# A change to a kernel

A Trainium2 kernel in raw Bass. Each change is traced through the code before it is run; then its result is given, and at the end why.

## The inputs

From the reference program:

~~~python
D_MODEL = 1024
BATCH = 1
SEQ = 512
DEPTH = 1
PLE_DIM = 256
D_RG = D_MODEL // 2
RG_BLOCKS = 8
RG_BLOCK = D_RG // RG_BLOCKS
CONV_WIDTH = 4
RG_C = 8.0
D_HG = D_MODEL // 2
HG_HEAD_DIM = 128
HG_HEADS = D_HG // HG_HEAD_DIM
HG_CHUNK = 64
D_MIX = D_RG + D_HG
D_IN = 2 * D_RG + 4 * D_HG
EPS = 1e-6
DEPTH_2 = 4
CTX_LEN = 256
GRID_W = 64
N_MIXERS = 3
N_CONV_LAYERS = (DEPTH_2 + 2) // N_MIXERS
N_RWKV_LAYERS = (DEPTH_2 + 1) // N_MIXERS
N_ATTN_LAYERS = DEPTH_2 // N_MIXERS
CONV_WIDTH_2 = 31
RWKV_HEAD = 64
RWKV_HEADS = D_MODEL // RWKV_HEAD
DECAY_LORA = 64
ICLR_LORA = 64
ATTN_HEAD = 128
ATTN_Q_HEADS = D_MODEL // 64
ATTN_KV_HEADS = ATTN_Q_HEADS // 2
ATTN_GROUP = ATTN_Q_HEADS // ATTN_KV_HEADS
ATTN_QW = ATTN_Q_HEADS * ATTN_HEAD
ATTN_KVW = ATTN_KV_HEADS * ATTN_HEAD
Q_BLOCK = 128
ROPE_THETA = 10000.0
AXIS_DIM = ATTN_HEAD // 2
NORM_EPS = 1e-6
LN_EPS = 1e-5
GN_EPS = 64e-5
_drawn_inputs = setup_inputs
def setup_inputs(seed=0):
    out = dict(first_inputs(seed))
    for name, value in second_inputs(seed + 1).items():
        if name != "x":
            out[name + "_2"] = value
    return out
def setup_inputs(seed=0):
    import zlib
    import numpy as np
    out = dict(_drawn_inputs(seed))
    spreads = {}
    factors = {'conv_b': 2.735,
     'rg_ba': 8.0,
     'rg_bx': 6.442,
     'hg_lb': 8.0,
     'ple_norm_w': 2.824,
     'b_ple_gate': 2.79,
     'norm_g_2': 2.88,
     'conv_db_2': 4.808,
     'conv_ln_g_2': 5.447,
     'conv_ln_b_2': 6.332,
     'rwkv_w1_2': 8.0,
     'rwkv_w2_2': 8.0,
     'rwkv_a0_2': 3.354,
     'rwkv_a1_2': 2.955,
     'rwkv_a2_2': 2.873,
     'rwkv_ln_g_2': 8.0,
     'rwkv_ln_b_2': 8.0,
     'attn_q_g_2': 8.0,
     'attn_k_g_2': 8.0,
     'final_g_2': 2.864}
    for name, (base, spread) in spreads.items():
        noise = np.random.default_rng([zlib.crc32(name.encode()), seed]).standard_normal(out[name].shape)
        drawn = base * np.exp(spread * noise) if base else spread * noise
        out[name] = jnp.asarray(drawn.astype(out[name].dtype))
    for name, factor in factors.items():
        out[name] = (out[name] * factor).astype(out[name].dtype)
    return out
~~~

## The kernel

This version passes the check below. Parts that the changes do not touch are left out, as marked.

~~~python
from contextlib import ExitStack
import numpy as np
import concourse.bass as bass
from concourse import mybir
P = 128
D = 1024
DT = D // P
TX, TC = 512, 256
TT = TX + TC
CH = 64
NCX, NCC = TX // CH, TC // CH
NSTEP = NCX + NCC
# ... lines 13 to 28 left out
def vector_table():
# ... lines 30 to 36 left out
             ("final_g_2", 8)]
    table, at = {}, 0
    for name, n in sizes:
        table[name] = (at, n)
        at += n
    return table, at
# ... lines 43 to 49 stand in the diff
    out = np.zeros((P, NCONST), np.float32)
    i, j = np.arange(P)[:, None], np.arange(P)[None, :]
    def put(name, a):
        out[:, CT[name][0]:CT[name][0] + CT[name][1]] = a
    put("ident", i == j)
    put("ones", np.ones((P, P)))
# ... lines 56 to 64 stand in the diff
    put("wkv_mask", np.concatenate(w, 1))
    return out
def rope_tables():
    row = np.repeat(np.arange(TX // 64), 64).astype(np.float32)
    col = (np.arange(TX) % 64).astype(np.float32)
    inv = (1.0 / (np.float32(10000.0) ** (np.arange(0, 64, 2, dtype=np.float32) / np.float32(64)))).astype(np.float32)
    ang = np.concatenate([inv[:, None] * row[None]] * 2 + [inv[:, None] * col[None]] * 2, 0).astype(np.float32)
    return np.concatenate([np.cos(ang), np.sin(ang)], 1).astype(np.float32)
def weight_plan():
    plan, start = [], {}
    def stage(name, body, mod=None):
        start[name] = len(plan)
        for n, b in enumerate(body):
# ... lines 78 to 144 left out
class Chain:
    def __init__(self, sem):
        self.sem, self.n, self.base = sem, 0, 0
    def inc(self, ins):
        self.n += 1
        ins.then_inc(self.sem, 1)
    def wait(self, eng):
        eng.wait_ge(self.sem, self.base + self.n)
    def link(self, eng, ins):
        self.inc(ins)
        self.wait(eng)
def two_blocks(nc, xT, pT, ctxT, vectors, consts, rope, weights, outT):
# ... lines 157 to 165 left out
    with ctx:
# ... lines 167 to 169 left out
        CON = ap(sb("con", [P, NCONST]))
# ... lines 171 to 173 left out
        TINY = ap(sb("tiny", [P, 128]))
# ... lines 175 to 177 left out
        PS = ap(ctx.enter_context(nc.psum_tensor("ps", [P, 4096], F32)))
# ... lines 179 to 193 left out
        def C(name, k=0, n=None):
            a = CT[name][0] + k
            return CON[:, a:a + (CT[name][1] if n is None else n)]
# ... lines 197 to 217 left out
        def carve():
            at = [0]
            area, room = AREA["a"], AREA["room"]
            def take(*shape):
                n = int(np.prod(shape))
                a = area[:, at[0]:at[0] + n]
                at[0] += n
                assert at[0] <= room, (at[0], room)
                if len(shape) == 1:
                    return a
                names_ = "abcd"[:len(shape)]
                kw = {c: s for c, s in zip(names_, shape)}
                return a.rearrange(f"p ({' '.join(names_)}) -> p {' '.join(names_)}", **kw)
            return take
        def dlink(ins):
            dve_chain.link(nc.vector, ins)
# ... lines 234 to 237 left out
        def vtt(o, a, b, op=ALU.mult):
            return nc.vector.tensor_tensor(o, a, b, op)
# ... lines 240 to 245 left out
        def act(o, a, f, **kw):
            return nc.scalar.activation(o, a, f, **kw)
        def mm(o, l, r, start=True, stop=True):
            return nc.tensor.matmul(o, l, r, start=start, stop=stop)
# ... lines 250 to 268 left out
        def round_block(a, upto):
            while done["round"] < upto:
# ... lines 271 to 274 left out
                act(PARTS["W"][:, j % 2, 0, :], RINGT[:, s, :], ACT.Copy).then_inc(rounded, 1)
# ... lines 276 to 299 left out
        def split_tiles(src, width, limit, area=None):
            base = next_use("split", len(src))
            Hh, Hl = (PARTS["H"][:, e] for e in range(2)) if area is None else area
            with nc.Block() as block:
                @block.scalar
                def _(a):
                    for k, x_ in enumerate(src):
                        act(Hh[:, k, 0:width], x_[:, 0:width], ACT.Copy).then_inc(split_hi, 1)
# ... lines 308 to 322 left out
        EPSC = {}
        for n, e in enumerate((EPS, LN_EPS, GN_EPS, 1e-12)):
            EPSC[e] = TINY[:, n:n + 1]
        def norm_stats(src, width, ones_name, scale, eps, rstd, sq, psum):
            n = len(src)
            base = next_use("norm", n)
            with nc.Block() as block:
# ... lines 330 to 340 left out
                def _(pe):
                    for k in range(n):
                        pe.wait_ge(sq_ready, base + k + 1)
                        product(psum, C(ones_name), sq[k % 2], width, k == 0, k == n - 1).then_inc(sq_used, 1)
        def layer_input(layer, T_, width, sq, rst, limit, keep=None):
# ... lines 346 to 351 left out
            with nc.Block() as block:
# ... lines 353 to 365 left out
                def _(a_):
                    for n, (k, a, b, c) in enumerate(tiles):
                        a_.wait_ge(in_scaled, base + n + 1)
                        if keep is None:
                            act(Hh[:, k, a:b], T_[:, k, a:b], ACT.Identity, bias=MODL[:, layer, k, c:c + 1]).then_inc(in_hi, 1)
# ... lines 371 to 378 left out
        with nc.Block() as block:
            @block.sync
            def _(sp):
                sp.dma_start(VEC, vectors).then_inc(loads, 16)
                sp.dma_start(X[:, :, 0:TX], xT.rearrange("(k p) t -> p k t", p=P)).then_inc(loads, 16)
                sp.dma_start(CON, consts).then_inc(loads, 16)
# ... lines 385 to 396 left out
        with nc.Block() as block:
# ... lines 398 to 400 left out
            def _(v):
# ... lines 402 to 409 left out
                E_ = TINY[:, 56:60]
# ... lines 411 to 433 left out
        take = carve()
# ... lines 435 to 451 left out
        with nc.Block() as block:
# ... lines 453 to 456 left out
            def _(pe):
                for m in range(24):
                    if m >= 2:
                        pe.wait_ge(bank_free, m - 1)
                    bank = PS[:, (m % 2) * 512:(m % 2) * 512 + 512]
# ... lines 462 to 469 left out
                            last = nc.tensor.transpose(PS[:, o + t * P:o + t * P + P], RAW[:, m - 17, t * P:t * P + P], C("ident"))
# ... lines 471 to 482 left out
            def _(a):
                for m in range(24):
                    round_block(a, m + 3)
                    a.wait_ge(blocks_done, PSTART["in1"] + m + 1)
                    bank = PS[:, (m % 2) * 512:(m % 2) * 512 + 512]
# ... lines 488 to 492 left out
                    act(o, i_, ACT.Copy).then_inc(bank_free, 1)
        xc_ready = sem("xc_ready")
        gates_done, rg_done = sem("gates_done"), sem("rg_done")
        with nc.Block() as block:
# ... lines 497 to 511 left out
            def _(pe):
                s = R.take_direct(pe)
                for m in range(4):
                    pe.wait_ge(xc_ready, m + 1)
                    for g in range(2):
                        bank = 2 * (m % 2) + g
# ... lines 518 to 524 left out
            def _(a):
# ... lines 526 to 528 left out
                for m in range(4):
                    for g in range(2):
                        a.wait_ge(rg_done, 2 * m + g + 1)
                        bank = 2 * (m % 2) + g
                        act((RG, IG)[g][:, m, :], PS[:, bank * 512:bank * 512 + 512], ACT.Sigmoid,
                            bias=V(("rg_ba", "rg_bx")[g], m)).then_inc(gates_done, 1)
        tanh_ready, root_asked, root_ready = sem("tanh_ready"), sem("root_asked"), sem("root_ready")
        with nc.Block() as block:
# ... lines 537 to 545 left out
            def _(v):
                for m in range(4):
                    v.wait_ge(tanh_ready, m + 1)
                    dlink(vtt(RG[:, m, :], AG[:, m, :], AG[:, m, :]))
                    stt(TH[:, m, :], RG[:, m, :], 1.0, TH[:, m, :], ALU.add, ALU.mult).then_inc(root_asked, 1)
# ... lines 551 to 583 left out
        with nc.Block() as block:
# ... lines 585 to 592 left out
            def _(v):
                v.wait_ge(eb_ready, 2)
                dlink(nc.vector.tensor_copy(BL, b4[:, :, CH - 1:CH]))
                vtt(b4, BL.broadcast_to([P, 32, CH]), b4, ALU.subtract).then_inc(db_ready, 1)
# ... lines 597 to 603 left out
        with nc.Block() as block:
# ... lines 605 to 614 left out
                        last = nc.tensor.transpose(PS[:, o:o + P], KD[:, h, u * P:u * P + P], C("ident"))
# ... lines 616 to 623 left out
            def _(a):
                for h in range(4):
                    a.wait_ge(kt_done, h + 1)
                    o = 2048 + (h % 2) * 512
                    act(KT[:, h, :], PS[:, o:o + 512], ACT.Copy).then_inc(kt_read, 1)
# ... lines 629 to 667 left out
        with nc.Block() as block:
# ... lines 669 to 675 left out
            def _(pe):
                pe.wait_ge(osq_ready, 1)
                for h in range(4):
                    mm(PS[:, h * 512:h * 512 + 512], C("ones"), osq[:, h, :]).then_inc(osum, 1)
# ... lines 680 to 687 left out
        def plain_split(src, width):
            def high(a, base, base_low):
                for k, x_ in enumerate(src):
                    act(PARTS["H"][:, 0, k, 0:width], x_[:, 0:width], ACT.Copy).then_inc(split_hi, 1)
# ... lines 692 to 696 left out
        def add_products(stage, width, gate, ahead=2, split=None):
# ... lines 698 to 702 left out
            with nc.Block() as block:
# ... lines 704 to 723 left out
                def _(v):
                    if split:
                        split[1](v, base_hi, base_low)
                    for m in range(DT):
                        v.wait_ge(blocks_done, PSTART[stage] + m + 1)
                        for a, b, c in halves:
# ... lines 730 to 732 left out
                            else:
                                stt(X[:, m, a:b], p, gate(m, c), X[:, m, a:b], ALU.mult, ALU.add).then_inc(freed_add, 1)
        add_products("out1", TX, None)
        take = carve()
# ... lines 737 to 755 left out
        with nc.Block() as block:
# ... lines 757 to 781 left out
            def _(a):
                for m in range(DT):
                    round_block(a, PSTART["gate1"] + m + 3)
                    a.wait_ge(blocks_done, PSTART["gate1"] + m + 1)
                    act(GT[:, m, :], PS[:, (m % 2) * 512:(m % 2) * 512 + 512], ACT.Sigmoid, bias=V("b_ple_gate", m)).then_inc(g_read, 1)
# ... lines 787 to 801 left out
        def conv_layer(layer, j_, width, next_mod):
# ... lines 803 to 850 left out
            with nc.Block() as block:
# ... lines 852 to 864 left out
                def _(a):
                    for m in range(DT):
# ... lines 867 to 871 left out
                        act(sa[:, m % 2, 0:width], PS[:, 0:width], ACT.Copy).then_inc(a_read, 1)
# ... lines 873 to 888 left out
                def _(g):
                    plink(nc.gpsimd.memset(YP, 0.0))
                    for m in range(DT):
# ... lines 892 to 902 left out
                        for (a, b, c) in halves:
                            nc.gpsimd.tensor_tensor(YP[:, m % 2, yoff[c]:yoff[c] + b - a], sa[:, m % 2, a:b], sb_[:, m % 2, a:b], ALU.mult).then_inc(s_free, 1)
# ... lines 905 to 928 left out
            with nc.Block() as block:
# ... lines 930 to 935 left out
                def _(a):
                    a.wait_ge(z_summed, 1)
                    act(ME[:, 0:width], PS[:, 0:width], ACT.Copy, scale=1.0 / D).then_inc(centred, 1)
# ... lines 939 to 949 left out
            def silu_and_high(a, base, base_low):
                for k in range(DT + 1):
                    if k < DT:
                        a.wait_ge(scaled, k + 1)
                        act(Z[:, k, 0:width], Z[:, k, 0:width], ACT.Silu, scale=V("conv_ln_g_2", j_ * DT + k),
                            bias=V("conv_ln_b_2", j_ * DT + k)).then_inc(silued, 1)
                    if k >= 1:
                        a.wait_ge(gated_, k)
                        act(Hh[:, k - 1, 0:width], Z[:, k - 1, 0:width], ACT.Copy).then_inc(split_hi, 1)
# ... lines 959 to 971 left out
        take = carve()
# ... lines 973 to 997 left out
        with nc.Block() as block:
# ... lines 999 to 1002 left out
            def _(v):
                for n, (mu, _g) in enumerate(groups):
                    for k in range(DT):
                        for a, b, c in HALF:
                            stt(LF[:, k, a:b], XX[:, k, a:b], V("rwkv_mu_2", mu * DT + k),
                                HP[:, k, hoff[c]:hoff[c] + b - a], ALU.mult, ALU.add).then_inc(l_ready, 1)
# ... lines 1009 to 1042 left out
            def _(a):
                taken = PSTART["lora"]
                def split_input(e):
                    for k in range(DT):
# ... lines 1047 to 1051 left out
                        act(PARTS["H"][:, 0, k, :], LF[:, k, :], ACT.Copy).then_inc(hi_ready, 1)
                split_input(0)
                e = 1
                for n, (kind, q, m) in enumerate(seq):
# ... lines 1056 to 1063 left out
                    if kind == "lora":
                        act((TW, TA)[q], src, (ACT.Tanh, ACT.Copy)[q]).then_inc(ev, 1)
# ... lines 1066 to 1069 left out
                    if kind in "wa":
                        ins = act(STG[:, sl, :], src, ACT.Sigmoid, bias=V({"w": "rwkv_w0_2", "a": "rwkv_a0_2"}[kind], q * DT + m))
                        at = (4 if kind == "w" else 6) + q
                    else:
                        ins = act(STG[:, sl, :], src, ACT.Silu if kind == "g" else ACT.Copy)
                        at = q
                    ins.then_inc(ev, 1)
                    a.wait_ge(ev, n + 1)
                    a.dma_start(rwkv_dram[m, at], STG[:, sl, :]).then_inc(slot_stored[sl], 16)
# ... lines 1079 to 1082 left out
                    sp.wait_ge(slot_stored[sl], 16 * ((NO - 2) // 4))
                sp.dma_start(x_dram, X.rearrange("p k t -> p (k t)")).then_inc(stores, 16)
                sp.wait_ge(stores, 16)
            @block.vector
            def _(v):
                mod_finish(2)
# ... lines 1089 to 1095 stand in the diff
        AR = [take(NSTEP, 2, CH) for _ in range(2)]
        EBC = [take(NSTEP) for _ in range(2)]
        BK = take(NSTEP, 2, CH)
        VS = take(TT + 2 * CH)
        BON, BONV, GATE = take(TT), take(TT), take(TT)
        O2 = take(2, TT)
        KK, A_, B_, C_, D_, E_, F_ = (take(TT) for _ in range(7))
        OS = take(TT)
        ST = take(2, CH)
        RS = take(CH)
# ... lines 1106 to 1117 stand in the diff
                                     "a_laid", "a_turned", "dve_inv", "n_masked", "p_ready", "t_done", "t_copied", "up_done",
                                     "pt_added", "state_ready", "r_done", "r_added", "u_done", "u_low", "u_high",
                                     "s_done", "o_done", "o_copied")}
        q_sem = {n: sem(n) for n in ("dve_q", "ar_ready", "v_ready", "v_turned", "v_copied", "g_done", "g_masked", "bk_decayed",
                                     "av_done", "bk_turned", "bonus_done", "a_laid", "a_turned", "p_ready",
                                     "f_dve", "f_summed", "f_act", "bonus_read")}
        def chunk3(t):
            return t.rearrange("p (n t) -> p n t", t=CH)
        def bank(n, w=512):
            return PS[:, n * 512:n * 512 + w]
        HS = (slice(0, 64), slice(64, 128))
        def prep_vector(v, d, i):
            ch = Chain(m_sem["dve_prep"])
# ... lines 1131 to 1140 left out
            ch.link(v, nc.vector.tensor_tensor_scan(C_[:, ::o], CM, B_[:, ::o], 0.0, ALU.mult, ALU.add))
            yield
            vtt(B_, C_, B_, ALU.subtract).then_inc(m_sem["b_ready"], 1)
            yield
            ch.link(v, vts(A_, IN[:, 6 + d, :], PC[:, 1:2], PC[:, 5:6], ALU.mult, ALU.add))
            yield
            ch.link(v, vtt(A_, A_, IN[:, 1, :]))
            yield
            if d == 0:
                ch.link(v, nc.vector.tensor_copy(BON, A_))
            else:
                ch.link(v, vtt(BON, BON, A_, ALU.add))
                yield
# ... lines 1154 to 1171 stand in the diff
                act(F_, KK, ACT.Square).then_inc(m_sem["kk_squared"], 1)
# ... lines 1173 to 1181 stand in the diff
                yield
            else:
                yield
                yield
                yield
            a.wait_ge(m_sem["b_ready"], 1)
            act(E_, C_, ACT.Exp, scale=-1.0).then_inc(m_sem["exp_ready"], 1)
            yield
            act(F_, B_, ACT.Exp).then_inc(m_sem["exp_ready"], 1)
            yield
            act(D_, C_, ACT.Exp).then_inc(m_sem["exp_ready"], 1)
# ... lines 1193 to 1305 stand in the diff
        O_ = PS[:, 7 * 512:7 * 512 + CH]
        CHAIN_SLOTS = 3 * NSTEP
        def chain_tensor(pe, d):
            for st in range(NSTEP):
                u = chunk_of(d, st)
                S = ST[:, st % 2, :]
                pe.wait_ge(m_sem["state_ready"], st + 1)
                for h in range(2):
                    last = mm(R_[HS[h]], AR[d][HS[h], u, 0, :], S[HS[h]])
# ... lines 1315 to 1321 stand in the diff
                for h in range(2):
                    last = mm(S_[HS[h]], BKT[d][:, u, h, :], UV[d][:, u, h, :])
                last.then_inc(m_sem["s_done"], 1)
                if st >= 1:
                    pe.wait_ge(m_sem["o_copied"], st)
                for h in range(2):
                    rc = slice(64, 128) if h == 0 else slice(0, 64)
                    mm(O_[HS[h]], UV[d][:, u, h, :], GM[d][:, u, h, rc], True, False)
                    last = mm(O_[HS[h]], S[HS[h]], AR[d][HS[h], u, 1, :], False, True)
                last.then_inc(m_sem["o_done"], 1)
                yield
        def chain_vector(v, d):
            nc.vector.memset(ST[:, 0, :], 0.0).then_inc(m_sem["state_ready"], 1)
            for st in range(NSTEP):
                u = chunk_of(d, st)
                v.wait_ge(m_sem["r_done"], st + 1)
                vtt(RS, R_, AV[d][:, u, :], ALU.add).then_inc(m_sem["r_added"], 1)
                yield
                v.wait_ge(m_sem["u_done"], st + 1)
                nc.vector.tensor_copy(UV[d][0:64, u, 0, :], U_[0:64]).then_inc(m_sem["u_low"], 1)
# ... lines 1342 to 1346 left out
                stt(ST[:, (st + 1) % 2, :], ST[:, st % 2, :], EBC[d][:, u:u + 1], S_, ALU.mult, ALU.add).then_inc(m_sem["state_ready"], 1)
                yield
        def chain_scalar(a, d):
            for st in range(NSTEP):
                u = chunk_of(d, st)
                yield
                a.wait_ge(m_sem["u_done"], st + 1)
                act(UV[d][64:128, u, 1, :], U_[64:128], ACT.Copy).then_inc(m_sem["u_high"], 1)
                yield
                a.wait_ge(m_sem["o_done"], st + 1)
                act(O2[:, d, u * CH:u * CH + CH], O_, ACT.Copy).then_inc(m_sem["o_copied"], 1)
                yield
        def advance(gen):
            return next(gen, None) if gen is not None else None
        def interleave(inv, chain, prep, start=0):
            done = 0
            for t in range(INV_SLOTS if inv is not None else CHAIN_SLOTS):
                advance(inv)
# ... lines 1365 to 1371 stand in the diff
                    pass
        def long_block(inv_d, chain_d, prep_d, i, load):
            with nc.Block() as block:
                @block.sync
                def _(sp):
                    if load is not None:
# ... lines 1378 to 1380 left out
                def _(pe):
                    if inv_d is None and prep_d == 0:
                        kk_sums(pe)
                    interleave(None if inv_d is None else inv_tensor(pe, inv_d, prep_d == 0), None if chain_d is None else chain_tensor(pe, chain_d), None)
# ... lines 1385 to 1393 left out
                def _(gp):
                    for s in q_sem.values():
                        gp.sem_clear(s)
                    if inv_d is not None:
                        inv_pool(gp)
        def products_block(d):
            with nc.Block() as block:
                @block.vector
                def _(v):
                    ch = Chain(q_sem["dve_q"])
                    if d == 0:
                        nc.vector.tensor_copy(VS[:, CH:CH + TT], IN[:, 2, :]).then_inc(q_sem["v_ready"], 1)
                    vtt(AR[d][:, :, 1, :], chunk3(IN[:, 0, :]), chunk3(D_)).then_inc(q_sem["ar_ready"], 1)
                    stt(AR[d][:, :, 0, :], chunk3(KK), -1.0, chunk3(F_), ALU.mult, ALU.mult).then_inc(q_sem["ar_ready"], 1)
                    at = CH - 1 if d == 0 else 0
                    ch.link(v, nc.vector.tensor_copy(EBC[d].rearrange("p (n o) -> p n o", o=1), chunk3(D_)[:, :, at:at + 1]))
# ... lines 1410 to 1427 stand in the diff
                        nc.vector.tensor_copy(GATE, IN[:, 3, :])
                        nc.vector.tensor_copy(PCF, PC[:, 3:5])
                    v.wait_ge(q_sem["av_done"], 1)
                    nc.vector.tensor_copy(AV[d], chunk3(PS[:, 2048:2048 + TT]))
                @block.tensor
                def _(pe):
# ... lines 1434 to 1443 stand in the diff
                        for h in range(2):
                            if g == 2:
                                pe.wait_ge(q_sem["g_masked"], h + 1)
# ... lines 1447 to 1453 stand in the diff
                        product(PS[:, 3072:3072 + TT], C("ones64"), BON, TT, True, True).then_inc(q_sem["bonus_done"], 1)
                    pe.wait_ge(q_sem["g_masked"], 6)
                    for u in range(NSTEP):
# ... lines 1457 to 1474 stand in the diff
                    for h in range(2):
                        a.wait_ge(q_sem["v_turned"], h + 1)
                        act(UV[d][:, :, h, :], chunk3(PS[:, (4 + 2 * h) * 512:(4 + 2 * h) * 512 + TT]), ACT.Copy).then_inc(q_sem["v_copied"], 1)
                    for h in (1, 0):
                        a.wait_ge(q_sem["bk_turned"], 2 - h)
                        act(BKT[d][:, :, h, :], chunk3(PS[:, h * 1024:h * 1024 + TT]), ACT.Copy)
                @block.gpsimd
                def _(gp):
                    for s in m_sem.values():
                        gp.sem_clear(s)
                    for e in range(2):
                        gp.wait_ge(q_sem["a_laid"], e + 1)
                        nc.gpsimd.tensor_tensor(grp[e]["NT0"], grp[e]["AT"], maskb(1), ALU.mult)
        def readout_block(dst):
            SQ_, RT_ = A_, B_
            with nc.Block() as block:
                @block.vector
                def _(v):
                    ch = Chain(q_sem["f_dve"])
# ... lines 1494 to 1502 left out
                def _(pe):
                    pe.wait_ge(q_sem["f_dve"], 1)
                    product(PS[:, 0:TT], C("ones64"), OS, TT, True, True).then_inc(q_sem["f_summed"], 1)
                    pe.wait_ge(q_sem["f_act"], 1)
                    product(PS[:, 1024:1024 + TT], C("ones64"), SQ_, TT, True, True).then_inc(q_sem["f_summed"], 1)
                @block.scalar
                def _(a):
                    a.wait_ge(q_sem["f_dve"], 2)
                    act(SQ_, OS, ACT.Square).then_inc(q_sem["f_act"], 1)
                    a.wait_ge(q_sem["f_summed"], 2)
                    act(RT_, PS[:, 1024:1024 + TT], ACT.Ln, scale=1.0 / CH, bias=EPSC[GN_EPS]).then_inc(q_sem["f_act"], 1)
# ... lines 1514 to 1516 left out
                def _(sp):
                    sp.wait_ge(q_sem["f_dve"], 6)
                    sp.dma_start(dst, OS).then_inc(y_out, 16)
        with nc.Block() as block:
            @block.scalar
            def _(a):
# ... lines 1523 to 1532 stand in the diff
                sp.dma_start(rwkv_dram[DT], rwkv_dram[0]).then_inc(y_out, 16)
                sp.dma_start(IN, rwkv_dram[0].rearrange("q p t -> p q t")).then_inc(loaded, 16)
        long_block(None, None, 0, 0, None)
        products_block(0)
        long_block(0, None, 1, 0, None)
        products_block(1)
# ... lines 1539 to 1549 left out
        take = carve()
# ... lines 1551 to 1567 left out
        take = carve()
# ... lines 1569 to 1595 left out
                            last = nc.tensor.transpose(PS[:, 3072 + t * P:3072 + t * P + P], VF[:, kinds[n - 1][1] % 2, t * P:t * P + P], C("ident"))
# ... lines 1597 to 1632 left out
        take = carve()
# ... lines 1634 to 1641 left out
        with nc.Block() as block:
# ... lines 1643 to 1663 left out
            def _(pe):
                for n in range(NT_ + 1):
                    if n < NT_:
# ... lines 1667 to 1669 left out
                        product(PS[:, (n % 2) * 1024:(n % 2) * 1024 + tiles[n][1]], C("ones"), SQ_[n % 2], tiles[n][1], True, True).then_inc(summed, 1)
                    if n >= 1:
# ... lines 1672 to 1675 left out
                        mm(PS[:, 2048 + (m % 2) * 512:2048 + (m % 2) * 512 + 512], C("rot"), tiles[m][0][:, 0:TX]).then_inc(roped, 1)
            @block.vector
            def _(v):
                v.wait_ge(loads, 128)
                for n in range(NT_ + 1):
                    if n < NT_:
                        x_, w, g_ = tiles[n]
                        v.wait_ge(rst_, n + 1)
                        stt(x_[:, 0:w], x_[:, 0:w], g_, RS_[n % 2][:, 0:w]).then_inc(normed, 1)
# ... lines 1685 to 1698 left out
        with nc.Block() as block:
# ... lines 1700 to 1725 left out
                        last = nc.tensor.transpose(PS[:, 2048 + k * P:2048 + k * P + P], PR[:, n % 2, k * P:k * P + P], C("ident"))
# ... lines 1727 to 1730 left out
                        last = nc.tensor.transpose(PS[:, 2048 + k * P:2048 + k * P + P], PR[:, n % 2, k * P:k * P + P], C("ident"))
# ... lines 1732 to 1764 left out
            def _(a):
# ... lines 1766 to 1771 left out
                def turned(n):
# ... lines 1773 to 1776 left out
                    act(PTS[:, h % 2, 0:4, qb * P:qb * P + P], PS[:, 2048:2560].rearrange("p (k t) -> p k t", k=4), ACT.Copy).then_inc(cp0, 1)
# ... lines 1778 to 1791 left out
        with nc.Block() as block:
# ... lines 1793 to 1810 left out
            def _(v):
                v.wait_ge(loads, 144)
                for m in range(DT):
                    v.wait_ge(blocks_done, PSTART["attnout"] + 2 * m + 2)
                    stt(X[:, m, 0:TX], PS[:, (m % 2) * 512:(m % 2) * 512 + 512], MODL[:, 2, 16 + m, 0:1], X[:, m, 0:TX],
                        ALU.mult, ALU.add).then_inc(added, 1)
# ... lines 1817 to 1819 left out
        take = carve()
# ... lines 1821 to 1874 left out
~~~

## The check

Each version is built for the chip and then run in the instruction-level simulator with its race detector on. The run must end, and the outputs must be finite and agree with the reference within bounds. A version can fail by a data race, a semaphore race, a deadlock, NaN or inf, wrong values, a read of memory that it has not written, or a refusal by the build. The simulator fills memory that was never written with NaN and refuses most reads of bytes that still belong to an earlier tile. The race detector takes semaphore waits and drains, with what follows from them, as order. Queue order serves between TensorE's matmuls and transposes, except in the row-tile case below; on another engine it does not order a compute instruction's write after an earlier compute instruction's read, whatever the distance. It also counts as data races, when nothing orders them, two engines on one PSUM bank and 32-partition quadrant, reads included; two matmuls from different row tiles of one tiling mode into one bank and quadrant; and two Pool instructions in which different Q7 cores both read or both write the same 16 partitions, the cores being counted from each operand's start partition. A wait on an engine's compute instruction covers its earlier compute instructions. Most reads of SBUF or PSUM bytes last written under another tensor's name are refused, padding included.

## Change 1, to the kernel above

~~~diff
--- before.py
+++ after.py
@@ -43,7 +43,7 @@
 VT, NVEC = vector_table()
 CT, NCONST = {}, 0
 for _n, _w in (("ident", 128), ("ones", 128), ("ones64", 128), ("rot", 128),
-               ("gla_mask", 128), ("inv_mask", 6 * 128), ("wkv_mask", 2 * 256)):
+               ("gla_mask", 128), ("ident2", 64), ("inv_mask", 6 * 64), ("wkv_mask", 2 * 256)):
     CT[_n] = (NCONST, _w)
     NCONST += _w
 def constants():
@@ -56,9 +56,10 @@
     put("ones64", i // 64 == j // 64)
     put("rot", np.where((j % 64 < 32) & (i == j + 32), -1.0, 0) + np.where((j % 64 >= 32) & (i == j - 32), 1.0, 0))
     put("gla_mask", (i // CH == j // CH) & (i <= j))
-    m = [((i // (2 * b) == j // (2 * b)) & (i // b != j // b)) for b in (1, 2, 4, 8, 16, 32)]
+    s, t = i % 64, j % 64
+    put("ident2", (s == t)[:, :64])
+    m = [((s // (2 * b) == t // (2 * b)) & (s // b != t // b))[:, :64] for b in (1, 2, 4, 8, 16, 32)]
     put("inv_mask", np.concatenate(m, 1))
-    s, t = i % 64, j % 64
     w = []
     for strict, incl in ((s < t, s <= t), (s > t, s >= t)):
         w += [np.where(j < 64, strict, incl), np.where(j < 64, incl, strict)]
@@ -1089,7 +1090,7 @@
         memory("scan", False)
         take = carve()
         GM = [take(NSTEP, 2, P) for _ in range(2)]
-        TINV = [take(NSTEP, P) for _ in range(2)]
+        TINV = [take(NSTEP, CH) for _ in range(2)]
         BKT = [take(NSTEP, 2, CH) for _ in range(2)]
         UV = [take(NSTEP, 2, CH) for _ in range(2)]
         AV = [take(NSTEP, CH) for _ in range(2)]
@@ -1106,12 +1107,9 @@
         PC = take(6)
         PCF = take(2)
         IN = X.rearrange("p k t -> p (k t)").rearrange("p (q t) -> p q t", q=8)
-        GU = 3
-        grp = [{n: take(GU, P) for n in ("AT", "T1", "NT0", "NT1")} for _ in range(2)]
-        for g_ in grp:
-            g_["PQ"], g_["PT"] = [take(GU, P) for _ in range(2)], [take(GU, P) for _ in range(2)]
+        GU = NSTEP // 2
+        grp = [{n: take(GU, CH) for n in ("AT", "T1", "NT0", "NT1", "PQ", "PT")} for _ in range(2)]
         CM = take(TT)
-        NSUP = NSTEP // (2 * GU)
         NLV = 5
         loaded, y_out = sem("pair_loaded"), sem("y_out")
         m_sem = {n: sem(n) for n in ("dve_prep", "kk_ready", "kk_squared", "kk_summed", "kk_logged", "kk_root", "b_ready", "exp_ready",
@@ -1154,18 +1152,16 @@
                 ch.link(v, stt(BON, IN[:, 0, :], PC[:, 2:3], BON, ALU.mult, ALU.mult))
             yield
             v.wait_ge(m_sem["exp_ready"], 3)
-            for h in range(2):
-                ch.link(v, vtt(BK[HS[h], :, 1 - h, :], chunk3(A_)[HS[h]], chunk3(E_)[HS[h]]))
-                yield
+            ch.link(v, vtt(BK[:, :, 1, :], chunk3(A_), chunk3(E_)))
+            yield
             if d == 0:
                 v.wait_ge(m_sem["kk_root"], 1)
                 ch.link(v, vtt(KK, KK, OS))
                 yield
             ch.link(v, vtt(A_, KK, IN[:, 6 + d, :]))
             yield
-            for h in range(2):
-                ch.inc(vtt(BK[HS[h], :, h, :], chunk3(A_)[HS[h]], chunk3(E_)[HS[h]]))
-                yield
+            ch.inc(vtt(BK[:, :, 0, :], chunk3(A_), chunk3(E_)))
+            yield
         def prep_scalar(a, d):
             if d == 0:
                 a.wait_ge(m_sem["kk_ready"], 1)
@@ -1173,9 +1169,9 @@
                 yield
                 yield
                 yield
-                for n, (lo, hi) in enumerate(((0, 512), (512, TT))):
+                for n, (lo, hi, at) in enumerate(KK_PARTS):
                     a.wait_ge(m_sem["kk_summed"], n + 1)
-                    act(OS[:, lo:hi], bank(2 + 3 * n, hi - lo), ACT.Ln, bias=EPSC[1e-12]).then_inc(m_sem["kk_logged"], 1)
+                    act(OS[:, lo:hi], PS[:, at:at + hi - lo], ACT.Ln, bias=EPSC[1e-12]).then_inc(m_sem["kk_logged"], 1)
                 yield
                 a.wait_ge(m_sem["kk_logged"], 2)
                 act(OS, OS, ACT.Exp, scale=-0.5).then_inc(m_sem["kk_root"], 1)
@@ -1193,113 +1189,99 @@
             yield
         def kk_sums(pe):
             pe.wait_ge(m_sem["kk_squared"], 1)
-            mm(bank(2), C("ones64"), F_[:, 0:512]).then_inc(m_sem["kk_summed"], 1)
-            mm(bank(5, TT - 512), C("ones64"), F_[:, 512:TT]).then_inc(m_sem["kk_summed"], 1)
-        identb = C("ident").rearrange("p (o t) -> p o t", o=1).broadcast_to([P, GU, P])
+            for lo, hi, at in KK_PARTS:
+                mm(PS[:, at:at + hi - lo], C("ones64"), F_[:, lo:hi]).then_inc(m_sem["kk_summed"], 1)
+        identb = C("ident2").rearrange("p (o t) -> p o t", o=1).broadcast_to([P, GU, CH])
         def maskb(level):
-            return C("inv_mask", level * P, P).rearrange("p (o t) -> p o t", o=1).broadcast_to([P, GU, P])
+            return C("inv_mask", level * CH, CH).rearrange("p (o t) -> p o t", o=1).broadcast_to([P, GU, CH])
+        def idh(h):
+            return CON[HS[h], CT["ident"][0] + 64 * h:CT["ident"][0] + 64 * h + 64]
         def bank3(n):
-            return bank(n, GU * P).rearrange("p (q t) -> p q t", q=GU)
-        INV_SLOTS = NSUP * 4 * NLV
+            return bank(n, GU * CH).rearrange("p (q t) -> p q t", q=GU)
+        KK_PARTS = ((0, 320, 6 * 512 + 192), (320, TT, 7 * 512 + 64))
+        INV_SLOTS = 4 * NLV
         LOAD_SLOTS = 8
-        KK_LEVEL = 3
-        def lay_out(v, d, s, e, ch, sems, n):
+        KK_LEVEL = 2
+        def lay_out(v, d, e, ch, sems):
             g = grp[e]
-            us = slice(GU * (2 * s + e), GU * (2 * s + e) + GU)
-            ch.link(v, nc.vector.tensor_copy(g["AT"][0:64, :, 0:64], GM[d][0:64, us, 0, 0:64]))
-            nc.vector.tensor_copy(g["AT"][64:128, :, 64:128], GM[d][64:128, us, 1, 64:128]).then_inc(sems["a_laid"], 1)
-            v.wait_ge(sems["a_laid"], n)
-            ch.link(v, vtt(g["PT"][s % 2], g["AT"], maskb(0)))
-            ch.link(v, vtt(g["PT"][s % 2], g["PT"][s % 2], identb, ALU.add))
-        def turn(pe, e, into, sems, n):
-            pe.wait_ge(sems["a_laid"], n)
+            us = slice(GU * e, GU * e + GU)
+            ch.link(v, nc.vector.tensor_copy(g["AT"][0:64], GM[d][0:64, us, 0, 0:64]))
+            nc.vector.tensor_copy(g["AT"][64:128], GM[d][64:128, us, 1, 64:128]).then_inc(sems["a_laid"], 1)
+            v.wait_ge(sems["a_laid"], e + 1)
+            ch.link(v, vtt(g["PT"], g["AT"], maskb(0)))
+            ch.link(v, vtt(g["PT"], g["PT"], identb, ALU.add))
+        def turn(pe, e, into, sems):
+            pe.wait_ge(sems["a_laid"], e + 1)
             for q in range(GU):
-                last = nc.tensor.transpose(bank(into)[:, q * P:q * P + P], grp[e]["AT"][:, q, :], C("ident"))
+                for h in range(2):
+                    last = mm(bank(into)[HS[h], q * CH:q * CH + CH], grp[e]["AT"][HS[h], q, :], idh(h))
             last.then_inc(sems["a_turned"], 1)
-        def first_p(v, s, e, ch, source, sems, n):
-            v.wait_ge(sems["a_turned"], n)
-            PQ = grp[e]["PQ"][s % 2]
+        def first_p(v, e, ch, source, sems):
+            v.wait_ge(sems["a_turned"], e + 1)
+            PQ = grp[e]["PQ"]
             ch.link(v, vtt(PQ, bank3(source), maskb(0)))
             vtt(PQ, PQ, identb, ALU.add).then_inc(sems["p_ready"], 1)
-        def starts_next(s, lv):
-            return lv == NLV - 1 and s + 1 < NSUP
         def inv_tensor(pe, d, kk_beside):
-            for s in range(NSUP):
-                for lv in range(NLV):
-                    for e in range(2):
-                        g, n = grp[e], (s * NLV + lv) * 2 + e
-                        if n >= 2:
-                            pe.wait_ge(m_sem["n_masked"], n - 1)
-                            pe.wait_ge(m_sem["p_ready"], n - 1)
+            for lv in range(NLV):
+                for e in range(2):
+                    g, n = grp[e], lv * 2 + e
+                    if n >= 2:
+                        pe.wait_ge(m_sem["n_masked"], n - 1)
+                        pe.wait_ge(m_sem["p_ready"], n - 1)
+                    for q in range(GU):
+                        for h in range(2):
+                            last = mm(bank(3 * e)[HS[h], q * CH:q * CH + CH], g[f"NT{lv % 2}"][HS[h], q, :], g["PQ"][HS[h], q, :])
+                    last.then_inc(m_sem["t_done"], 1)
+                    if kk_beside and lv == KK_LEVEL and e == 1:
+                        kk_sums(pe)
+                    yield
+                for e in range(2):
+                    g, n = grp[e], lv * 2 + e
+                    pe.wait_ge(m_sem["t_copied"], n + 1)
+                    if lv > 0:
+                        pe.wait_ge(m_sem["pt_added"], 2 * (lv - 1) + e + 1)
+                    for q in range(GU):
+                        for h in range(2):
+                            last = mm(bank(3 * e + 1)[HS[h], q * CH:q * CH + CH], g["T1"][HS[h], q, :], g["PT"][HS[h], q, :])
+                    if lv < NLV - 1:
                         for q in range(GU):
-                            last = mm(bank(3 * e)[:, q * P:q * P + P], g[f"NT{(s * NLV + lv) % 2}"][:, q, :], g["PQ"][s % 2][:, q, :])
-                        last.then_inc(m_sem["t_done"], 1)
-                        if kk_beside and s == 0 and lv == KK_LEVEL and e == 1:
-                            kk_sums(pe)
-                        yield
-                    for e in range(2):
-                        g, n = grp[e], (s * NLV + lv) * 2 + e
-                        if starts_next(s, lv):
-                            turn(pe, e, 3 * e + 2, m_sem, 2 * s + e + 1)
-                        pe.wait_ge(m_sem["t_copied"], n + 1)
-                        if lv > 0:
-                            pe.wait_ge(m_sem["pt_added"], 2 * (s * (NLV - 1) + lv - 1) + e + 1)
-                        if kk_beside and s == 0 and lv == KK_LEVEL:
-                            pe.wait_ge(m_sem["kk_logged"], e + 1)
-                        for q in range(GU):
-                            last = mm(bank(3 * e + 1)[:, q * P:q * P + P], g["T1"][:, q, :], g["PT"][s % 2][:, q, :])
-                        if lv < NLV - 1:
-                            for q in range(GU):
-                                last = mm(bank(3 * e + 2)[:, q * P:q * P + P], g["PT"][s % 2][:, q, :], g["T1"][:, q, :])
-                        last.then_inc(m_sem["up_done"], 1)
-                        yield
+                            for h in range(2):
+                                last = mm(bank(3 * e + 2)[HS[h], q * CH:q * CH + CH], g["PT"][HS[h], q, :], g["T1"][HS[h], q, :])
+                    last.then_inc(m_sem["up_done"], 1)
+                    yield
         def inv_pool(gp):
-            for s in range(NSUP):
-                for lv in range(NLV):
-                    for e in range(2):
-                        g, n = grp[e], (s * NLV + lv) * 2 + e
-                        if n < 2:
-                            continue
-                        if lv == 0:
-                            gp.wait_ge(m_sem["a_laid"], 2 * (s - 1) + e + 1)
-                        if n >= 4:
-                            gp.wait_ge(m_sem["t_done"], n - 3)
-                        nc.gpsimd.tensor_tensor(g[f"NT{(s * NLV + lv) % 2}"], g["AT"], maskb(lv + 1), ALU.mult).then_inc(m_sem["n_masked"], 1)
+            for lv in range(1, NLV):
+                for e in range(2):
+                    g, n = grp[e], lv * 2 + e
+                    if n >= 4:
+                        gp.wait_ge(m_sem["t_done"], n - 3)
+                    nc.gpsimd.tensor_tensor(g[f"NT{lv % 2}"], g["AT"], maskb(lv + 1), ALU.mult).then_inc(m_sem["n_masked"], 1)
         def inv_scalar(a):
-            for s in range(NSUP):
-                for lv in range(NLV):
-                    for e in range(2):
-                        n = (s * NLV + lv) * 2 + e
-                        a.wait_ge(m_sem["t_done"], n + 1)
-                        act(grp[e]["T1"], bank3(3 * e), ACT.Copy).then_inc(m_sem["t_copied"], 1)
-                        yield
+            for lv in range(NLV):
+                for e in range(2):
+                    n = lv * 2 + e
+                    a.wait_ge(m_sem["t_done"], n + 1)
+                    act(grp[e]["T1"], bank3(3 * e), ACT.Copy).then_inc(m_sem["t_copied"], 1)
                     yield
-                    yield
+                yield
+                yield
         def inv_vector(v, d):
             ch = Chain(m_sem["dve_inv"])
-            for s in range(NSUP):
-                for lv in range(NLV):
-                    for e in range(2):
-                        if starts_next(s, lv):
-                            if e == 0:
-                                v.wait_ge(m_sem["n_masked"], (s + 1) * 2 * NLV - 2)
-                            lay_out(v, d, s + 1, e, ch, m_sem, 2 * s + e + 1)
-                        yield
-                    for e in range(2):
-                        g, n = grp[e], (s * NLV + lv) * 2 + e
-                        PQ, PT = g["PQ"][s % 2], g["PT"][s % 2]
-                        v.wait_ge(m_sem["up_done"], n + 1)
-                        if lv > 0:
-                            v.wait_ge(m_sem["pt_added"], 2 * (s * (NLV - 1) + lv - 1) + e + 1)
-                        if lv == NLV - 1:
-                            u0 = GU * (2 * s + e)
-                            ch.inc(vtt(TINV[d][:, u0:u0 + GU, :], bank3(3 * e + 1), PT, ALU.add))
-                        else:
-                            vtt(PQ, bank3(3 * e + 2), PQ, ALU.add).then_inc(m_sem["p_ready"], 1)
-                            vtt(PT, bank3(3 * e + 1), PT, ALU.add).then_inc(m_sem["pt_added"], 1)
-                        if starts_next(s, lv):
-                            first_p(v, s + 1, e, ch, 3 * e + 2, m_sem, 2 * s + e + 1)
-                        yield
+            for lv in range(NLV):
+                yield
+                yield
+                for e in range(2):
+                    g, n = grp[e], lv * 2 + e
+                    PQ, PT = g["PQ"], g["PT"]
+                    v.wait_ge(m_sem["up_done"], n + 1)
+                    if lv > 0:
+                        v.wait_ge(m_sem["pt_added"], 2 * (lv - 1) + e + 1)
+                    if lv == NLV - 1:
+                        ch.inc(vtt(TINV[d][:, GU * e:GU * e + GU, :], bank3(3 * e + 1), PT, ALU.add))
+                    else:
+                        vtt(PQ, bank3(3 * e + 2), PQ, ALU.add).then_inc(m_sem["p_ready"], 1)
+                        vtt(PT, bank3(3 * e + 1), PT, ALU.add).then_inc(m_sem["pt_added"], 1)
+                    yield
         def chunk_of(d, st):
             return (NCX + st) % NSTEP if d == 0 else NSTEP - 1 - st
         R_, U_, S_ = (PS[:, 6 * 512 + n * CH:6 * 512 + n * CH + CH] for n in range(3))
@@ -1315,7 +1297,9 @@
                 last.then_inc(m_sem["r_done"], 1)
                 yield
                 pe.wait_ge(m_sem["r_added"], st + 1)
-                mm(U_, TINV[d][:, u, :], RS).then_inc(m_sem["u_done"], 1)
+                for h in range(2):
+                    last = mm(U_[HS[h]], TINV[d][HS[h], u, :], RS[HS[h]])
+                last.then_inc(m_sem["u_done"], 1)
                 yield
                 pe.wait_ge(m_sem["u_low"], st + 1)
                 pe.wait_ge(m_sem["u_high"], st + 1)
@@ -1365,7 +1349,7 @@
                 while chain is not None and done * INV_SLOTS < (t + 1) * CHAIN_SLOTS:
                     advance(chain)
                     done += 1
-                if inv is None or (t >= start and t % 4 < 2):
+                if inv is None or t >= start:
                     advance(prep)
             for gen in (inv, chain, prep):
                 for _ in gen or ():
@@ -1410,18 +1394,19 @@
                     for g in range(3):
                         if g == 2:
                             v.wait_ge(q_sem["g_masked"], 4)
-                            for e_ in range(2):
-                                lay_out(v, d, 0, e_, ch, q_sem, e_ + 1)
+                            lay_out(v, d, 0, ch, q_sem)
                         for h in range(2):
                             n = 2 * g + h
                             v.wait_ge(q_sem["g_done"], n + 1)
                             m = C("wkv_mask", d * 256 + h * P, P).rearrange("p (o t) -> p o t", o=1).broadcast_to([P, 4, P])
                             vtt(GM[d][:, 4 * g:4 * g + 4, h, :], bank(2 * (g % 2) + h).rearrange("p (q t) -> p q t", q=4), m).then_inc(q_sem["g_masked"], 1)
+                    v.wait_ge(q_sem["g_masked"], 6)
+                    lay_out(v, d, 1, ch, q_sem)
                     e = EBC[d].rearrange("p (n o) -> p n o", o=1).broadcast_to([P, NSTEP, P])
                     b = BK.rearrange("p n s t -> p n (s t)")
                     vtt(b, b, e).then_inc(q_sem["bk_decayed"], 1)
                     for e_ in range(2):
-                        first_p(v, 0, e_, ch, e_, q_sem, e_ + 1)
+                        first_p(v, e_, ch, e_, q_sem)
                     if d == 1:
                         v.wait_ge(q_sem["bonus_done"], 1)
                         vtt(BONV, PS[:, 3072:3072 + TT], VS[:, CH:CH + TT])
@@ -1434,10 +1419,9 @@
                     if d == 0:
                         pe.wait_ge(q_sem["v_ready"], 1)
                     for h in range(2):
-                        idh = CON[HS[h], CT["ident"][0] + 64 * h:CT["ident"][0] + 64 * h + 64]
                         for c in range(NSTEP):
                             o = (4 + 2 * h) * 512 + c * CH
-                            last = nc.tensor.transpose(PS[:, o:o + CH], VS[HS[h], (c + h) * CH:(c + h) * CH + P], idh)
+                            last = nc.tensor.transpose(PS[:, o:o + CH], VS[HS[h], (c + h) * CH:(c + h) * CH + P], idh(h))
                         last.then_inc(q_sem["v_turned"], 1)
                     pe.wait_ge(q_sem["ar_ready"], 2)
                     for g in range(3):
@@ -1447,7 +1431,8 @@
                             o = 1 if h == 0 else -1
                             for q in range(4):
                                 u = 4 * g + q
-                                last = mm(bank(2 * (g % 2) + h)[:, q * P:q * P + P], BK[HS[h], u].rearrange("p s t -> p (s t)"), AR[d][HS[h], u, ::o, :])
+                                for k_ in range(2):
+                                    last = mm(bank(2 * (g % 2) + h)[HS[k_ ^ h], q * P:q * P + P], BK[HS[h], u, k_, :], AR[d][HS[h], u, ::o, :])
                             last.then_inc(q_sem["g_done"], 1)
                     pe.wait_ge(q_sem["v_copied"], 2)
                     if d == 1:
@@ -1457,18 +1442,17 @@
                         for h in range(2):
                             kr = HS[1 - h]
                             last = mm(PS[HS[h], 2048 + u * CH:2048 + u * CH + CH], GM[d][kr, u, h, 64 * h:64 * h + 64], UV[d][kr, u, h, :])
-                        if u == 2:
-                            for e_ in range(2):
-                                turn(pe, e_, e_, q_sem, e_ + 1)
+                        if u in (2, 8):
+                            turn(pe, u // 6, u // 6, q_sem)
                     last.then_inc(q_sem["av_done"], 1)
                     pe.wait_ge(q_sem["bk_decayed"], 1)
                     for h in (1, 0):
                         if h == 0:
                             pe.wait_ge(q_sem["p_ready"], 2)
-                        idh = CON[HS[h], CT["ident"][0] + 64 * h:CT["ident"][0] + 64 * h + 64]
                         for u in range(NSTEP):
                             o = h * 1024 + u * CH
-                            last = nc.tensor.transpose(PS[:, o:o + CH], BK[HS[h], u].rearrange("p s t -> p (s t)"), idh)
+                            for k_ in range(2):
+                                last = mm(PS[HS[k_ ^ h], o:o + CH], BK[HS[h], u, k_, :], idh(h))
                         last.then_inc(q_sem["bk_turned"], 1)
                 @block.scalar
                 def _(a):
@@ -1523,10 +1507,8 @@
                 a.preload_act_table_set(LN_EXP)
             @block.vector
             def _(v):
-                nc.vector.memset(CM, 1.0)
                 nc.vector.memset(VS, 0.0)
-                for g in grp:
-                    dlink(nc.vector.memset(g["AT"], 0.0))
+                dlink(nc.vector.memset(CM, 1.0))
                 dlink(nc.vector.memset(chunk3(CM)[:, :, 0:1], 0.0))
             @block.sync
             def _(sp):
~~~

### Trace

1. Hunks in order.
- Constants: `inv_mask` narrows to 6*64 columns and `ident2` (64) is added.
- `TINV` becomes `take(NSTEP, CH)`. `GU` becomes 6, each `grp` tile is [P, 6, 64], and PQ/PT are single.
- `prep_vector`: `BK` writes cover all partitions, slot 1 from `A_` and `E_`, slot 0 from the KK product.
- `prep_scalar`/`kk_sums`: the sums move from banks 2 and 5 to bank 6 columns 192-511 and bank 7 columns 64-511 (`KK_PARTS`).
- Inverse: one pass of 20 slots, 64-row tiles, `KK_LEVEL` 2. The wait on `kk_logged` goes.
- `chain_tensor`: U_ is two half matmuls. `interleave`: prep advances at every `t >= start`.
- `products_block`: half matmuls for G and the BK turn; layout 1 comes after the third G group.
- Initial memsets: `AT` is no longer cleared.

2. Shapes and constants. `inv_mask` is six [:, :64] slices, 384 wide, matching 6*64. `maskb(level)` steps by CH. `bank3` spans 6*64 = 384 columns, inside one 512-column bank. `AT` was zeroed because its off-diagonal blocks stayed unwritten. Now `g["AT"][0:64]` and `g["AT"][64:128]` write all of it, so dropping the memset leaves no unwritten byte. `CM` is linked before its column 0 is rewritten. Space: per group, old 4*384 + 4*384 = 3072 floats, new 6*384 = 2304; `TINV` halves. It shrinks.

3. BK meaning. Before, for h=1, slot 0 held the A_ product and fell on output partitions 0-63. Now slot k_ of half h goes to `HS[k_ ^ h]`: h=1, k_=1 (A_) goes to `HS[0]`, k_=0 to `HS[1]`; h=0 goes straight. Same layout in GM. The BK turn uses `mm(PS[HS[k_ ^ h], ...], BK[HS[h], u, k_, :], idh(h))`, with out = lhsT.T @ identity, the transpose, at the same partitions. Values agree.

4. Row tiles sharing a bank and quadrant? G: bank 2*(g%2)+h has row half h only. BK turn: h=0 in banks 0-1, h=1 in banks 2-3. Inverse and `turn`: row half h writes column half h, so a quadrant sees one row half. U_: likewise. Between phases, the h=1 BK turn writes bank 2, where an h=0 G product stood; `pe.wait_ge(q_sem["g_masked"], 6)` stands between. Clean.

5. Products order. `lay_out(0)` needs u 0-5; groups 0 and 1 give 0-7, with `g_masked` 4 waited. `lay_out(1)` needs 6-11, with `g_masked` 6 waited. `turn` at u=2 uses e=0, at u=8 e=1 (8//6), waiting `a_laid` 1 and 2, neither of which depends on PE work after G. `first_p` reads banks 0 and 1; the h=0 BK turn overwrites them after `p_ready` 2, whose increments follow linked PSUM reads. Closed.

6. Inverse loop. First trip n=0,1: NT0, PQ, PT come from products. lv=1, n=2: waits `n_masked` 1 and `p_ready` 1; Pool's n=2 is its first increment. Pool n=4 rewrites NT0 after `t_done` 1, the reader at n=0. T1 of n=2 is rewritten after `t_done` 3, behind the PE products at n=0. Bank 3e is refilled after `t_copied`; banks 3e+1 and 3e+2 after `pt_added` and `p_ready`. Last trip lv=4 writes TINV only, and PT gets four additions per group, matching 2*(lv-1)+e+1. Sound.

7. The moved sums. Chain areas are `R_, U_, S_` in bank 6 columns 0-191 and `O_` in bank 7 columns 0-63. The new sums use the remaining columns of those same banks, so bytes are disjoint but banks are not. Is a chain running beside `kk_sums`? `long_block` passes both `inv_tensor(pe, inv_d, prep_d == 0)` and `chain_tensor(pe, chain_d)`. The loop of calls (lines 1539-1549) is left out; `interleave` with inv, chain and a prep start, plus `LOAD_SLOTS = 8`, shows a block with inverse, chain and the next pair's prep. After `long_block(0, None, 1, ...)` and `products_block(1)`, direction 1 still needs its inverse, direction 0 its chain, and the next pair its prep 0.

8. Write side in that block, assuming start 8. `kk_sums` sits at PE slot t=9. At t=8 the chain has made the advances with done*20 < 324, so 17 of them: through U_ of st=5. ACT's `Square` is prep's first advance at t=8, behind `u_high` of st=5; the vector `u_low` of st=5 also precedes t=8 prep work. PE waits `kk_squared` 1, so those bank 6 reads are covered, provided that the left-out head of `prep_vector` increments `kk_ready` there. It must also fall within two advances, since Vector at t=10 waits for `up_done` of a later PE slot; that line is unseen.

9. Read side. `act(OS[:, lo:hi], PS[:, at:at + hi - lo], ACT.Ln, ...)` reads bank 6, then bank 7, on all partitions, at the fourth prep advance, t=11. ACT's chain by then has made 22 advances (done*20 < 432): its last real one is `o_copied` of st=6. PE's advance number 22 at t=11 is R_ of st=7: `pe.wait_ge(m_sem["state_ready"], st + 1)` and then matmuls into bank 6. Does anything put the Ln before it or after it? `state_ready` comes from Vector, which waits `s_done`; that matmul waits `u_high` of st=6, an ACT instruction before the Ln. PE's `o_copied` wait also names an instruction before it. `kk_logged` is now waited only by ACT itself.

10. Does it depend on the slot? After the Ln, the first ACT instruction that PE waits on is a later `u_high` or `o_copied`. R_ and U_ of a step come before the `u_high` wait; of ACT's increments, S_ waits only `u_high`. Wherever the Ln sits in ACT's queue with chain steps still to come, some bank 6 matmul is unordered with it. Vector's `vtt(RS, R_, AV...)` reads the same bank, too, before its `kk_root` wait need apply. The Trainium skill's PSUM page says a different address in the same bank and quadrant still collides, reads included. Formerly banks 2 and 5 lay outside the chain, and the removed `pe.wait_ge(m_sem["kk_logged"], e + 1)` guarded them.

11. Weighing. Values, shapes, inverse waits and row tiles hold up. The fault to meet first is the PSUM bank conflict of steps 9 and 10, present whenever a pair's prep 0 runs beside a chain, which the unseen loop very probably does. A deadlock from the narrower `kk_ready` window is possible but rests on unseen lines. Forecast: the race detector reports ScalarE's Ln in bank 6 or 7 against a chain access.

Verdict before the run: it fails with a data race (chance of passing: 14 in 100).

### Result

The version failed with a data race.

~~~text
PsumBankConflict: PSUM bank conflict (core 0): Activation READ(ps) and the earlier DVE READ(ps) both use PSUM bank 6, partitions 0-31, and nothing orders them: the earlier instruction is DVE instruction #963 and engine Activation is only synchronized with DVE instructions through #959.
Prior Instruction I-11724 : DVE TensorScalarPtr wait:S[state_ready_90]>=7 out=[dt.float32@scratch_scan_set+30936:[[39917, 128], [1, 64]]] in=[dt.float32@scratch_scan_set+30872:[[39917, 128], [1, 64]], dt.float32@scratch_scan_set+18434:[[39917, 128], [1, 1]], dt.float32@ps_set+3200:[[4096, 128], [1, 64]]] op0=AluOpType.mult reverse0=False op1=AluOpType.add reverse1=False apply_transpose=False is_tensor_scalar_addr=False is_scalar_tensor_tensor=True is_tensor_tensor_scan=False negate_second_output=False  update:S[state_ready_90]++1
Current Instruction I-11840 : ACT Activation wait:S[kk_summed_76]>=1 out=[dt.float32@scratch_scan_set+30104:[[39917, 128], [1, 320]]] in=[dt.float32@ps_set+3264:[[4096, 128], [1, 320]], dt.float32@tiny_set+3:[[128, 128], [1, 1]], 1, 0] func=ActivationFunctionType.Ln  update:S[kk_logged_77]++1
~~~

## Trying a fix

Steps 9 and 10 found this: the first Ln reads ps+3264 in bank 6, unordered with Vector #963, which reads S_ at ps+3200; ordering stops at #959. Likely banks 2 and 5 again suffice, with `kk_logged` guards and the Ln moved into PE slot 9, where its absence would otherwise deadlock.

~~~diff
--- before.py
+++ after.py
@@ -1168,9 +1168,9 @@
                 act(F_, KK, ACT.Square).then_inc(m_sem["kk_squared"], 1)
                 yield
-                yield
-                yield
                 for n, (lo, hi, at) in enumerate(KK_PARTS):
                     a.wait_ge(m_sem["kk_summed"], n + 1)
                     act(OS[:, lo:hi], PS[:, at:at + hi - lo], ACT.Ln, bias=EPSC[1e-12]).then_inc(m_sem["kk_logged"], 1)
+                yield
+                yield
                 yield
                 a.wait_ge(m_sem["kk_logged"], 2)
@@ -1199,5 +1199,5 @@
         def bank3(n):
             return bank(n, GU * CH).rearrange("p (q t) -> p q t", q=GU)
-        KK_PARTS = ((0, 320, 6 * 512 + 192), (320, TT, 7 * 512 + 64))
+        KK_PARTS = ((0, 512, 2 * 512), (512, TT, 5 * 512))
         INV_SLOTS = 4 * NLV
         LOAD_SLOTS = 8
@@ -1241,4 +1241,6 @@
                     if lv > 0:
                         pe.wait_ge(m_sem["pt_added"], 2 * (lv - 1) + e + 1)
+                    if kk_beside and lv == KK_LEVEL:
+                        pe.wait_ge(m_sem["kk_logged"], e + 1)
                     for q in range(GU):
                         for h in range(2):
~~~

At n=5 the `p_ready` wait for 4 frees banks 2 and 5, and `kk_logged` protects both Ln reads from the next products. Moving two yields behind the Ln puts it at t=9 for start 8, before PE slot 10, and leaves later advances in place. The risks are a deadlock if the unseen start differs, an earlier write of `OS` meeting a left-out access, and a second hidden fault. Passing is more likely than not. Chance of passing: 71 in 100.

The patched version passed the check.

The run confirms that with the sums in banks 2 and 5 and the `kk_logged` guard nothing is reported; it was not run on a chip. The patch cures the conflict, giving up the guard-free sums beside the chain. The wait also holds bank 3e+1's products and could stand before bank 3e+2's. "Moved into PE slot 9" is loose: the Ln is ACT's, in slot t = 9 if the start is 8. The deadlock and the `yield` moves rest on an unseen start; neither was tested alone.

## Why change 1 failed

Two engines may not use one PSUM bank and 32-partition quadrant without order between them, reads included, by the check's rule. Before the change the sums stood outside the chain's banks, and PE's `kk_logged` wait kept the inverse off them until the Ln had read. The Trainium skill's PSUM page measures ScalarE-read with VectorE-read collisions as an error with wrong data, so a chip is exposed when the two overlap in time.

The trace in hindsight. Steps 9 and 10 decided it. The reported partner is Vector's `S_` read in the `stt` of st = 6; step 9 followed the `R_` matmul of st = 7, and step 10 added `vtt(RS, R_...)`. These are other pairs of the same fault, not reported by this run.

Recounted: 17 advances at t = 8, 22 at t = 11, `kk_sums` at slot 9, 3072 against 2304 floats.

The result settles step 7's doubt: a chain does run beside the sums. Step 8's deadlock doubt is answered: the Ln that waits `kk_summed` ran, and the patched version passed with `prep_vector`, the `Square` advance and `KK_LEVEL` unchanged, so `kk_ready` comes in time. Step 8's "within two advances" is false for its start of 8. Vector's chain advance 18 at t = 9 is the `stt` of st = 5, ahead of prep. It needs the `s_done` that PE gives only after `kk_sums` in slot 9, so `kk_ready` must come in the first advance, at t = 8. Steps 7 to 9 rested on left-out calls and an assumed start of 8.

To carry over. When scratch sums move into spare columns of a PSUM bank that a concurrent chain uses, check every access, reads included, by bank and quadrant across engines, and see which waits the old banks had that the move removes.
